# A change to a kernel

A Trainium2 kernel in Tile. Each change is traced through the code before it is run; then its result is given, and at the end why.

## The inputs

From the reference program:

~~~python
D_MODEL = 1024
BATCH = 1
SEQ = 512
DEPTH = 2
N_HEADS = 4
HEAD_DIM = 64
BR_WIDTH = N_HEADS * HEAD_DIM
N_BRANCH = 5
N_MEM = 256
ROPE_THETA = 10000.0
EPS = 1e-6
Q_BLOCK = 128
DSA_TOPK_MAX = 256
IDX_HEADS = 4
IDX_DIM = 32
KV_LATENT = 128
NSA_KV_DIM = 64
CMP_LEN = 32
CMP_STRIDE = 16
CMP_HIDDEN = 128
SLC_BLOCK = 64
SLC_TOPN = 16
WINDOW = 512
FORCE_SCORE = 1e4
N_IN = sum(n for _, n in IN_LAYOUT)
kernel_name = 'gated_parallel_hybrid_trunk'
_drawn_inputs = setup_inputs
def setup_inputs(seed: int = 0) -> dict:
    key = jax.random.key(seed)
    ks = jax.random.split(key, 24)
    f32 = jnp.float32
    def nrm(k, shape, fan_in):
        return jax.random.normal(k, shape, f32) * fan_in ** -0.5
    def gain(k, shape):
        return 1.0 + 0.02 * jax.random.normal(k, shape, f32)
    return {
        'x': jax.random.normal(ks[0], (BATCH, SEQ, D_MODEL), f32),
        'mem': jax.random.normal(ks[1], (BATCH, N_MEM, D_MODEL), f32),
        'positions': jnp.broadcast_to(jnp.arange(SEQ, dtype=jnp.int32), (BATCH, SEQ)),
        'norm_g': gain(ks[2], (DEPTH, D_MODEL)),
        'w_in': nrm(ks[3], (DEPTH, D_MODEL, N_IN), D_MODEL),
        'kv_norm': gain(ks[4], (DEPTH, KV_LATENT)),
        'w_uk': nrm(ks[5], (DEPTH, KV_LATENT, BR_WIDTH), KV_LATENT),
        'w_uv': nrm(ks[6], (DEPTH, KV_LATENT, BR_WIDTH), KV_LATENT),
        'fox_bias': jnp.linspace(1.0, 4.0, N_HEADS, dtype=f32)[None, :] + 0.1 * jax.random.normal(ks[7], (DEPTH, N_HEADS), f32),
        'nsa_pe_k': 0.1 * jax.random.normal(ks[8], (DEPTH, CMP_LEN, NSA_KV_DIM), f32),
        'nsa_pe_v': 0.1 * jax.random.normal(ks[9], (DEPTH, CMP_LEN, NSA_KV_DIM), f32),
        'nsa_wc1_k': nrm(ks[10], (DEPTH, CMP_LEN * NSA_KV_DIM, CMP_HIDDEN), CMP_LEN * NSA_KV_DIM),
        'nsa_wc2_k': nrm(ks[11], (DEPTH, CMP_HIDDEN, NSA_KV_DIM), CMP_HIDDEN),
        'nsa_wc1_v': nrm(ks[12], (DEPTH, CMP_LEN * NSA_KV_DIM, CMP_HIDDEN), CMP_LEN * NSA_KV_DIM),
        'nsa_wc2_v': nrm(ks[13], (DEPTH, CMP_HIDDEN, NSA_KV_DIM), CMP_HIDDEN),
        'mem_norm': gain(ks[14], (DEPTH, D_MODEL)),
        'w_mem_kv': nrm(ks[15], (DEPTH, D_MODEL, 2 * BR_WIDTH), D_MODEL),
        'w_branch': nrm(ks[16], (DEPTH, N_BRANCH, BR_WIDTH, D_MODEL), BR_WIDTH),
        'w_out': nrm(ks[17], (DEPTH, D_MODEL, D_MODEL), D_MODEL),
        'final_norm': gain(ks[18], (D_MODEL,)),
    }
def setup_inputs(seed=0):
    import zlib
    import numpy as np
    out = dict(_drawn_inputs(seed))
    spreads = {}
    factors = {'norm_g': 3.679,
     'kv_norm': 8.0,
     'nsa_pe_k': 8.0,
     'nsa_pe_v': 4.06,
     'mem_norm': 8.0,
     'final_norm': 2.911}
    for name, (base, spread) in spreads.items():
        noise = np.random.default_rng([zlib.crc32(name.encode()), seed]).standard_normal(out[name].shape)
        drawn = base * np.exp(spread * noise) if base else spread * noise
        out[name] = jnp.asarray(drawn.astype(out[name].dtype))
    for name, factor in factors.items():
        out[name] = (out[name] * factor).astype(out[name].dtype)
    return out
~~~

## The kernel

This version passes the check below. Parts that the changes do not touch are left out, as marked.

~~~python
from contextlib import ExitStack, nullcontext
from types import SimpleNamespace
import numpy as np
import concourse.bass as bass
import concourse.tile as tile
from concourse import mybir
from concourse._compat import with_exitstack
F32 = mybir.dt.float32
F32R = mybir.dt.float32r
BF16 = mybir.dt.bfloat16
I32 = mybir.dt.int32
AF = mybir.ActivationFunctionType
OP = mybir.AluOpType
AX = mybir.AxisListType
PSUM = bass.MemoryType.PSUM
L = 2
D = 1024
T = 512
KT = 8
NB = 4
NM = 256
EPS = 1e-6
NEG = -1e30
REPL = -3e38
NST = 23
IN_LAYOUT = (
    ('dsa_q', 256), ('dsa_ckv', 128), ('idx_q', 128), ('idx_k', 32), ('idx_w', 4), ('dsa_z', 256),
    ('fox_q', 256), ('fox_k', 256), ('fox_v', 256), ('fox_f', 4), ('fox_z', 256),
    ('sb_q', 256), ('sb_k', 256), ('sb_v', 256), ('sb_z', 256),
    ('nsa_q', 256), ('nsa_kc', 64), ('nsa_vc', 64), ('nsa_ks', 64), ('nsa_vs', 64),
    ('nsa_kw', 64), ('nsa_vw', 64), ('nsa_g', 12), ('nsa_z', 256),
    ('mem_q', 256), ('mem_z', 256), ('merge', 5120),
)
OFF = {}
# ... lines 35 to 38 left out
FOXF, IDX_W, GATES = 96, 100, 104
def _tiles():
    t = {}
    a = np.arange
    def c(name, idx):
        return OFF[name] + np.asarray(idx)
# ... lines 45 to 61 left out
    for p in range(2):
        for n in ('sb_q', 'sb_k', 'sb_v', 'fox_q', 'fox_k', 'fox_v', 'mem_q', 'dsa_q', 'nsa_q', 'dsa_z', 'fox_z', 'sb_z', 'nsa_z', 'mem_z'):
            t[n, p] = c(n, 128 * p + a(128))
    for n in range(5):
        for m in range(8):
            t['merge', n, m] = c('merge', n * 1024 + m * 128 + a(128))
    return t
PAIRS = [('v2', 'iq'), ('k1', 'k2')]
PAIRS += [(('sb_q', 0), ('sb_k', 0)), (('sb_q', 1), ('sb_k', 1))]
PAIRS += [('ckv', 'v1'), (('dsa_q', 0), ('dsa_q', 1)), (('nsa_q', 0), ('nsa_q', 1))]
PAIRS += [(('fox_q', 0), ('fox_k', 0)), (('fox_q', 1), ('fox_k', 1)), (('mem_q', 0), ('mem_q', 1))]
PAIRS += [((z, 0), (z, 1)) for z in ('dsa_z', 'fox_z', 'sb_z', 'nsa_z', 'mem_z')]
PAIRS += [(('merge', n, 2 * m), ('merge', n, 2 * m + 1)) for n in range(5) for m in range(4)]
VTOK = ['sb_v', 'fox_v']
CH = {}
# ... lines 77 to 82 left out
NCH = len(CH)
V_NG, V_MG, V_KV, V_FB, V_PK, V_PV, V_L = 0, 8, 16, 17, 18, 34, 50
V_FIN = 2 * V_L
V_INV, V_OQ, V_OK, V_BD = (V_FIN + i for i in range(8, 12))
V_N = V_BD + 12
# ... lines 88 to 96 left out
        def cols(idx):
            o = np.zeros((KT, 128, 128), f)
            ok = idx >= 0
            o[:, :, ok] = w3[:, :, idx[ok]]
            return o.transpose(1, 0, 2)
# ... lines 102 to 165 left out
def trunk(ctx: ExitStack, tc: tile.TileContext, xt, memt, pos, wall, small, vec, ca, cb, out, dbg=None):
    nc = tc.nc
    dep_info = mybir.DependencyInfo(mybir.DependencyClass.NoSync, mybir.DependencyReason.DATA)
    def after(ins, *earlier):
        for e in earlier:
            if e is not None:
                tc.add_manual_dep(ins.ins, e.ins.name, dep_info, reason="issue order")
    def pool(name, bufs=1, **kw):
        return ctx.enter_context(tc.tile_pool(name=name, bufs=bufs, **kw))
    const = pool("const")
    big = pool("big")
    wts = pool("wts")
# ... lines 178 to 180 left out
    ps = pool("ps", space=PSUM)
    dr = pool("dr", space=bass.MemoryType.DRAM)
    def slot(name, dt=F32, shape=(128, 512)):
        return st.tile(list(shape), dt, name=name, tag="st")
    def bank(name, tag, shape=(128, 512)):
        return ps.tile(list(shape), F32, name=name, tag=tag, bufs={"pj": 3, "S": 2, "T": 3}[tag])
    xs = big.tile([128, KT, T], F32, name="x0", tag="xa")
    posi = slot("posi", I32)
    VEC = const.tile([128, V_N], F32, name="VEC")
# ... lines 190 to 194 left out
    CA = const.tile([128, 896], F32, name="CA")
    nc.sync.dma_start(CA, ca)
    ident = CA[:, 0:128]
    MB = CA[:, 128:640]
# ... lines 199 to 201 left out
    def vcol(c, n=1):
        return VEC[:, c:c + n]
    ones1 = const.tile([128, 1], F32, name="ones1")
    nc.vector.memset(ones1, 1.0)
    identb = const.tile([128, 128], BF16, name="identb")
    sbm = const.tile([128, 256], BF16, name="sbm")
    ntri = const.tile([128, 128], F32R, name="ntri")
    nones = const.tile([128, 128], F32R, name="nones")
    def cast_constants():
        cbs = st.tile([128, 512], F32, name="cbs", tag="st")
        nc.sync.dma_start(cbs, cb[:, 0:512])
        nc.scalar.activation(identb, ident, AF.Copy)
        nc.scalar.activation(sbm, cbs[:, 0:256], AF.Copy)
        nc.scalar.activation(ntri, cbs[:, 256:384], AF.Copy)
        nc.scalar.activation(nones, cbs[:, 384:512], AF.Copy)
    def mm(out_, lhsT, rhs, start, stop, **kw):
        return nc.tensor.matmul(out_, lhsT, rhs, start=start, stop=stop, **kw)
    def mm3(out_, whi, wlo, rhi, rlo, start, stop):
        mm(out_, whi, rhi, start, False)
        mm(out_, whi, rlo, False, False)
        return mm(out_, wlo, rhi, False, stop)
    def split(raw, hi, lo, scale=None):
        if scale is None:
            nc.scalar.activation(hi, raw, AF.Copy)
            nc.vector.tensor_sub(lo, raw, hi.bitcast(F32))
        else:
            nc.scalar.activation(hi, raw, AF.Copy, scale=scale)
            nc.vector.scalar_tensor_tensor(lo, raw, scale, hi.bitcast(F32), op0=OP.mult, op1=OP.subtract)
    def load(l, key, half):
        with early():
            r = wts.tile([128, 1024], F32, name="wraw", tag="raw", bufs=2)
            nc.sync.dma_start(r, wall[l, CH[key], :, 1024 * half:1024 * half + 1024])
        return r
    def wload(l, key, half):
        r = load(l, key, half)
        with early():
            hi = wts.tile([128, 1024], F32R, name="whi", tag="whi", bufs=3)
            lo = wts.tile([128, 1024], F32R, name="wlo", tag="wlo", bufs=3)
            split(r, hi, lo)
        return hi, lo
    prio = [3000]
    def early():
        return tc.high_priority(offset=prio[0]) if prio[0] else nullcontext()
    def rsqrt4(ss, n, cols):
        v = sm.tile([128, 4], F32, name="rs_v")[:, :cols]
        nc.vector.tensor_scalar(v, ss, 1.0 / n, EPS, op0=OP.mult, op1=OP.add)
        a = sm.tile([128, 4], I32, name="rs_a")[:, :cols]
        nc.vector.tensor_scalar(a, v.bitcast(I32), 1, None, op0=OP.logical_shift_right)
        b = sm.tile([128, 4], I32, name="rs_b")[:, :cols]
        nc.vector.tensor_scalar(b, a, -1.0, 1597463007.0, op0=OP.mult, op1=OP.add)
        y = b.bitcast(F32)
        for _ in range(3):
            t1 = sm.tile([128, 4], F32, name="rs_t")[:, :cols]
            nc.vector.scalar_tensor_tensor(t1, y, -0.5, y, op0=OP.mult, op1=OP.mult)
            t2 = sm.tile([128, 4], F32, name="rs_u")[:, :cols]
            nc.vector.tensor_mul(t2, t1, v)
            y2 = sm.tile([128, 4], F32, name="rs_y")[:, :cols]
            nc.vector.scalar_tensor_tensor(y2, t2, 1.5, y, op0=OP.add, op1=OP.mult)
            y = y2
        return y
    def rowb(cols_ap, n):
        p = bank("rowb", "T")
        for i in range(n):
            nc.tensor.transpose(p[:, 128 * i:128 * i + 128], cols_ap[:, i:i + 1].to_broadcast([128, 128]), ident)
        return p
    def sumsq(tiles, n):
        p = bank("ssq", "T")[:, :4]
        last = None
        for k, sq in enumerate(tiles):
            for i in range(n):
                m = mm(p[:, i:i + 1], sq[:, 128 * i:128 * i + 128], ones1, last is None, k == len(tiles) - 1, skip_group_check=True)
                after(m, last)
                last = m
        return p[:, :n]
    def squares(xs):
        a = None
        for x in xs:
            s = slot("sq")[:, :x.shape[1]]
            nc.scalar.activation(s, x, AF.Square)
            if a is None:
                a = s
            else:
                nc.vector.tensor_add(a, a, s)
        return a
    def rows_sb(p, n, name):
        r = slot(name)[:, :n]
        nc.scalar.activation(r, p[:, :n], AF.Copy)
        return r
    def rotary_tables():
        posf = slot("posf")
        nc.vector.tensor_copy(posf, posi)
        TWO_PI = 6.283185307179586
# ... lines 294 to 296 left out
        MAGIC = 12582912.0
# ... lines 298 to 308 left out
        tabs.cosQ = const.tile([128, T], F32, name="cosQ")
        tabs.sinQ = const.tile([128, T], F32, name="sinQ")
        tabs.rot = dr.tile([128, 2, T], F32, name="rot")
# ... lines 312 to 315 left out
    def memory_rows():
        rmem = const.tile([128, NM], F32, name="rmem")
        memp = [slot("memx", shape=(128, 2, NM)) for _ in range(4)]
        for j in range(4):
            nc.sync.dma_start(memp[j], memt[:, 2 * j:2 * j + 2])
        y = rsqrt4(sumsq([squares([memp[k // 2][:, k % 2] for k in range(KT)])], 2), D, 2)
        nc.scalar.activation(rmem, rowb(y, 2)[:, :NM], AF.Copy)
        tabs.rmem = rmem
        yield
    state = {"tanh": [], "ln": [], "set": None, "set2": None, "lnphase": False}
    def lnexp(*a, **k):
        i = nc.scalar.activation(*a, **k)
        after(i, state["set"])
        state["ln"].append(i)
        return i
    def tanh(*a, **k):
        i = nc.scalar.activation(*a, **k)
        after(i, state["set2"])
        state["tanh"].append(i)
        return i
    def ln_phase():
        s1 = nc.scalar.preload_act_table_set("natural_log_exp_and_others")
        after(s1, *state["tanh"])
        state.update(tanh=[], ln=[], set=s1, set2=None, lnphase=True)
    def tanh_phase():
        s2 = nc.scalar.preload_act_table_set("exp_and_others")
        after(s2, *state["ln"])
        state.update(set2=s2, lnphase=False)
    def gate(o, x):
        if state["lnphase"]:
            lnexp(o, x, AF.Exp, scale=-1.0)
            lnexp(o, o, AF.Ln, bias=ones1)
            lnexp(o, o, AF.Exp, scale=-1.0)
            return 2.0, OP.mult
        tanh(o, x, AF.Tanh, scale=0.5)
        return 1.0, OP.add
    def gated(out_, x, y):
        g = wk.tile([128, T], F32, name="G", tag="G", bufs=3)[:x.shape[0], :x.shape[1]]
        c, op = gate(g, x)
        nc.vector.scalar_tensor_tensor(out_, g, c, y, op0=op, op1=OP.mult)
    def rope(p):
        sw = slot("sw")
        for r in range(0, 128, 64):
            a, b = slice(r, r + 32), slice(r + 32, r + 64)
            nc.scalar.activation(sw[a], p[b], AF.Copy)
            nc.scalar.activation(sw[b], p[a], AF.Copy)
        t1 = slot("rt1")
        nc.vector.tensor_mul(t1, p, tabs.cosQ)
        nc.vector.tensor_mul(sw, sw, tabs.sinQ)
        nc.vector.tensor_add(t1, t1, sw)
        return t1
    def rope_index(x, r, cosI, sinI):
        p = bank("sw_p", "T")[r]
        mm(p, perm[r, r], x[r], True, True)
        t1 = slot("rt1")
        t2 = slot("rt2")
        nc.vector.tensor_mul(t1[r], x[r], cosI[r])
        nc.vector.tensor_mul(t2[r], p, sinI[r])
        nc.vector.tensor_add(t1[r], t1[r], t2[r])
        return t1
    f32 = lambda ap: ap.bitcast(F32)
    lower, upper = slice(0, 64), slice(64, 128)
    def low(o, raw, hi, scale):
        if scale is None:
            nc.vector.tensor_sub(o, raw, f32(hi))
        else:
            nc.vector.scalar_tensor_tensor(o, raw, scale, f32(hi), op0=OP.mult, op1=OP.subtract)
    def q_stack(r, scale=0.125):
        res = []
        for a, b in ((lower, upper), (upper, lower)):
            s = slot("Qs", F32R)
            nc.scalar.activation(s[a], r[a], AF.Copy, scale=scale)
            low(s[b], r[a], s[a], scale)
            res.append(s)
        return res
    def k_stack(r, outs, kl):
        for s, a, b in ((outs[0], lower, upper), (outs[1], upper, lower)):
            nc.scalar.activation(s[a], r[a], AF.Copy)
            nc.scalar.activation(s[b], r[a], AF.Copy)
            low(kl[a], r[a], s[a], None)
    def shared_k(r, a):
        b = upper if a is lower else lower
        s = slot("Ks", F32R)
        kl = slot("Kl", F32R)
        nc.scalar.activation(s[a], r[a], AF.Copy)
        nc.scalar.activation(s[b], r[a], AF.Copy)
        low(kl[a], r[a], s[a], None)
        low(kl[b], r[a], s[a], None)
        return s, kl
    def hl(raw, scale=None, n=T):
        hi = slot("hi", F32R)[:, :n]
        lo = slot("lo", F32R)[:, :n]
        split(raw, hi, lo, scale)
        return hi, lo
    def qk(out_, Q, Ks, Kl, e, qs, ks, stop=True):
        r = slice(64 * e, 64 * e + 64)
        a = mm(out_, Q[:, qs], Ks[:, ks], True, False)
        b = mm(out_, Q[r, qs], Kl[r, ks], False, stop)
        return a, b
    def proj(w, hh, n=T):
        whi, wlo = w
        p = bank("pj", "pj")[:, :n]
        for k in range(KT):
            mm3(p, whi[:, 128 * k:128 * k + 128], wlo[:, 128 * k:128 * k + 128], hh[0][:, k], hh[1][:, k], k == 0, k == KT - 1)
        return p
    def proj_tok(l, key, hh, ntok, o):
        w = [wload(l, key, 0), wload(l, key, 1)]
        for t in range(ntok):
            p = bank("pj", "pj")[:, :256]
            for k in range(KT):
                hi, lo = w[k // 4]
                c = slice(256 * (k % 4), 256 * (k % 4) + 256)
                ts = slice(128 * t, 128 * t + 128)
                mm(p, hh[0][:, k, ts], hi[:, c], k == 0, False)
                mm(p, hh[1][:, k, ts], hi[:, c], False, False)
                mm(p, hh[0][:, k, ts], lo[:, c], False, k == KT - 1)
            evac(o[:, t], p)
            yield
    cnt = [0]
    def evac(o, i):
        cnt[0] += 1
        if cnt[0] % 2:
            nc.scalar.activation(o, i, AF.Copy)
        else:
            nc.vector.tensor_copy(o, i)
    def softmax_p(S, n, mask, sums):
        P = wk.tile([128, T], F32, name="P", tag="P", bufs=3)[:, :n]
        nm = sm.tile([128, 1], F32, name="nm", bufs=6)
        nc.vector.tensor_tensor_reduce(P, S, mask, -1.0, 3e38, OP.add, OP.min, nm)
        nc.scalar.activation(P, P, AF.Exp, bias=nm, scale=-1.0, accum_out=sums)
        return P
    def transposed(P, nblk):
        pt = bank("pt", "T")
        for j in range(nblk):
            nc.tensor.transpose(pt[:, 128 * j:128 * j + 128], P[:, 128 * j:128 * j + 128], ident)
        o = wk.tile([128, T], F32, name="PT", tag="PT", bufs=3)[:, :128 * nblk]
        evac(o, pt[:, :128 * nblk])
        return o
    def pv(Y, pr, e, V, PT, nblk, last):
        for j in range(nblk):
            m = mm(Y[64 * e:64 * e + 64, pr], V(j), PT[:, 128 * j:128 * j + 128], j == 0, j == nblk - 1)
            if j == 0 and last.get(e) is not None:
                after(m, last[e])
        last[e] = m
    def causal_block(i, heads, sums, mask, V, res):
        n = 128 * (i + 1)
        Y, last = None, {}
        for h in range(4):
            S = bank("S", "S")
            heads(h, i, S[:, :max(n, 256)], slice(128 * i, 128 * i + 128), slice(0, max(n, 256)))
            P = softmax_p(S[:, :n], n, mask, sums[:, h:h + 1])
            PT = transposed(P, i + 1)
            if Y is None:
                Y = bank("Y", "T", (128, 2, 128))
# ... lines 470 to 473 left out
    def inv_sums(sums, n):
        r = sm.tile([128, 16], F32, name="rsum", bufs=3)[:, :n]
        nc.vector.tensor_scalar(r, sums, 1e-30, None, op0=OP.max)
        nc.vector.reciprocal(r, r)
        return r
    def head_rows(r, gate=None):
        rb_ = sm.tile([128, 4, 64], F32, name="rb_", bufs=1)
        rr = r[:, :, None].to_broadcast([128, 4, 64])
        if gate is None:
            nc.scalar.activation(rb_, rr, AF.Copy)
        else:
            nc.vector.tensor_mul(rb_, rr, gate[:, :, None].to_broadcast([128, 4, 64]))
        p = bank("hr", "T", (128, 2, 128))
        for pr in range(2):
            nc.tensor.transpose(p[:, pr], rb_[:, 2 * pr:2 * pr + 2].rearrange("p h d -> p (h d)"), ident)
        return p
    def finish_y(y, i, Yhl):
        c = slice(128 * i, 128 * i + 128)
        split(y, Yhl[0][:, :, c], Yhl[1][:, :, c])
    def y_tiles():
        a = wk.tile([128, 2, T], F32R, name="yhi", tag="yhi", bufs=2)
        b = wk.tile([128, 2, T], F32R, name="ylo", tag="ylo", bufs=2)
        return a, b
    def yt(name, bufs=2):
        return sm.tile([128, 2, 128], F32, name=name, bufs=bufs)
    def gated_y(i, Y, r, Z, Yhl):
        rows = head_rows(r)
        g = yt("g")
        nc.vector.tensor_mul(g, rows, Z[:, :, 128 * i:128 * i + 128])
        y = yt("y")
        nc.vector.tensor_mul(y, Y, g)
        finish_y(y, i, Yhl)
    xspill = dr.tile([128, KT, T], F32, name="xspill")
    tabs = SimpleNamespace()
    def run(gen):
        for _ in gen:
            pass
    def weave(*gens):
        live = [[0.0, 1.0 / n, k, g] for k, (g, n) in enumerate(gens)]
        while live:
            w = min(live, key=lambda x: (x[0], x[2]))
            w[0] += w[1]
            if next(w[3], "end") == "end":
                live.remove(w)
    def chain(*gens):
        for g in gens:
            yield from g
    def layer(l, xs, ssq):
        vo = l * V_L
        lv = SimpleNamespace()
        def norm():
            lv.wsm = wk.tile([128, 704], F32, name="wsm", tag="wsm", bufs=1)
            nc.sync.dma_start(lv.wsm, small[l])
            rb = rows_sb(rowb(rsqrt4(ssq, D, 4), 4), T, "rb")
            h_hi = big.tile([128, KT, T], F32R, name="h_hi", tag="hhi")
            h_lo = big.tile([128, KT, T], F32R, name="h_lo", tag="hlo")
            for k in range(KT):
                hr = slot("hr")
                nc.vector.scalar_tensor_tensor(hr, xs[:, k], vcol(vo + V_NG + k), rb, op0=OP.mult, op1=OP.mult)
                split(hr, h_hi[:, k], h_lo[:, k])
            lv.hh = (h_hi, h_lo)
        def pj(key, half=0):
            return proj(wload(l, key, half), lv.hh)
        def silu2(key, res):
            Z = wk.tile([128, 2, T], F32, name="Z", tag="Z", bufs=2)
            res.append(Z)
            for p in range(2):
                z = pj((key, 0), p)
                gated(Z[:, p], z, z)
                yield
        def merge(b, Yhl, first=False, last=False):
            for half in range(2):
                wb = wload(l, f'wb{b}', half)
                for m in range(4 * half, 4 * half + 4):
                    gp = pj(('merge', b, 2 * (m // 2)), m % 2)
                    G = wk.tile([128, T], F32, name="G", tag="G", bufs=3)
                    gc, gop = gate(G, gp)
                    p = bank("pj", "pj")
                    for k in range(2):
                        c = slice(512 * k + 128 * (m % 4), 512 * k + 128 * (m % 4) + 128)
                        mm3(p, wb[0][:, c], wb[1][:, c], Yhl[0][:, k], Yhl[1][:, k], k == 0, k == 1)
                    acc = lv.acc[:, m]
                    if first:
                        nc.vector.scalar_tensor_tensor(acc, G, gc, p, op0=gop, op1=OP.mult)
                    else:
                        pr = wk.tile([128, T], F32, name="prod", tag="prod", bufs=2)
                        nc.vector.scalar_tensor_tensor(pr, G, gc, p, op0=gop, op1=OP.mult)
                        nc.vector.tensor_add(acc, acc, pr)
                    if last:
                        g = slot("g_hi", F32R), slot("g_lo", F32R)
                        split(acc, *g)
                        lv.g.append(g)
                    yield
        def small_proj():
# ... lines 568 to 570 left out
            for k, o in enumerate((cosI, sinI)):
                nc.sync.dma_start(o, bass.AP(tensor=rot.tensor, offset=rot[0:1, k].offset, ap=[[0, 4], [64 * T, 2], [4 * T, 16], [1, T]]))
            p = pj('v2')
            lv.v2 = slot("v2")
            nc.scalar.activation(lv.v2, p, AF.Copy)
            yield
            iq = slot("iq")
            nc.scalar.activation(iq, pj('v2', 1), AF.Copy)
            lv.smt = sm.tile([128, NB, 32], F32, name="smt", bufs=1)
            pt = bank("smt_p", "T")
            for i in range(NB):
                nc.tensor.transpose(pt[:, 32 * i:32 * i + 32], lv.v2[fr, 128 * i:128 * i + 128], ident[fr, fr])
            nc.vector.tensor_copy(lv.smt, pt[:, :128].rearrange("p (i c) -> p i c", c=32))
            lv.wI = sm.tile([128, NB, 4], F32, name="wI", bufs=1)
# ... lines 585 to 594 left out
            nc.scalar.activation(khi[r], kr[r], AF.Copy)
            for c in (64, 96):
                nc.vector.tensor_sub(Ki[c:c + 32], kr[r], f32(khi[r]))
            qr = rope_index(iq, slice(0, 128), cosI, sinI)
            qhi = slot("qhi", F32R)
            nc.scalar.activation(qhi, qr, AF.Copy)
            yield
            a = {i: wk.tile([128, 128 * (i + 1)], F32, name=f"score{i}", tag=f"score{i}", bufs=1) for i in range(1, NB)}
            for h in range(4):
                Qi = slot("Qi", F32R)
                r = slice(32 * h, 32 * h + 32)
                for c in (0, 64):
                    nc.scalar.activation(Qi[c:c + 32], qr[r], AF.Copy)
                    nc.vector.tensor_sub(Qi[c + 32:c + 64], qr[r], f32(qhi[r]))
                for i in range(1, NB):
                    n = 128 * (i + 1)
                    S = bank("S", "S")[:, :n]
                    mm(S, Qi[:, 128 * i:128 * i + 128], Ki[:, 0:n], True, True)
                    if h == 0:
                        nc.vector.tensor_scalar(a[i], S, 0.0, lv.wI[:, i, 0:1], op0=OP.max, op1=OP.mult)
                    else:
                        R = wk.tile([128, T], F32, name="R", tag="P", bufs=3)[:, :n]
                        nc.scalar.activation(R, S, AF.Relu)
                        nc.vector.scalar_tensor_tensor(a[i], R, lv.wI[:, i, h:h + 1], a[i], op0=OP.mult, op1=OP.add)
                yield
            for i in range(1, NB):
                nc.vector.tensor_add(a[i][:, 128 * i:], a[i][:, 128 * i:], tri)
            lv.work = a
            lv.sel_mask = [tri]
        fr = slice(96, 128)
        def forget_gates():
            u = slot("fu")
            nc.vector.tensor_scalar(u[fr], lv.v2[fr], VEC[fr, vo + V_FB:vo + V_FB + 1], None, op0=OP.add)
            fe = slot("fe")
            nc.scalar.activation(fe[fr], u[fr], AF.Abs)
            lnexp(fe[fr], fe[fr], AF.Exp, scale=-1.0)
            lnexp(fe[fr], fe[fr], AF.Ln, bias=ones1[fr])
            nc.vector.scalar_tensor_tensor(u[fr], u[fr], 0.0, fe[fr], op0=OP.min, op1=OP.subtract)
            nc.vector.memset(fe[fr], 1.0)
            nc.vector.tensor_tensor_scan(lv.v2[fr], fe[fr], u[fr], 0.0, OP.mult, OP.add)
        def forget_rows():
            chi = slot("chi", F32R)
            clo = slot("clo", F32R)
            split(lv.v2[fr], chi[fr], clo[fr])
            cbt = slot("cbt")
            nc.sync.dma_start(cbt[fr], cb[fr, 512:1024])
            sel = slot("sel", F32R)
            nc.scalar.activation(sel[fr], cbt[fr], AF.Copy)
            lv.FE = []
            for k, oc in ((0, V_OQ), (2, V_OK)):
                p = bank("fox_e", "pj")
                mm(p, sel[fr, 128 * k:128 * k + 128], chi[fr], True, False)
                mm(p, sel[fr, 128 * k + 128:128 * k + 256], clo[fr], False, True)
                e_ = slot("FE", F32R)
                nc.vector.tensor_scalar(e_, p, vcol(oc), None, op0=OP.add)
                lv.FE.append(e_)
        def topk():
            for r in range(16):
                for i in range(1, NB):
                    m8 = sm.tile([128, 8], F32, name="m8", bufs=4)
                    nc.vector.max(m8, lv.work[i])
                    nc.vector.match_replace(lv.work[i], m8, lv.work[i], REPL)
                    yield
            for i in range(1, NB):
                nc.vector.tensor_scalar(lv.work[i], lv.work[i], -2e38, NEG, op0=OP.is_ge, op1=OP.mult)
                lv.sel_mask.append(lv.work[i])
                yield
        def qk_pair(qkey, pr, Q, K, Kl):
            Q += q_stack(pj((qkey, pr)))
            yield
            p = pj((qkey, pr), 1)
            kk = [slot("Ks", F32R) for _ in range(3)]
            k_stack(p, kk, kk[2])
            K += kk[:2]
            Kl.append(kk[2])
            yield
        def sb_pair(pr):
            yield from qk_pair('sb_q', pr, lv.QC, lv.KC, lv.KlC)
        def sb_v():
            lv.VC = wk.tile([128, NB, 256], F32, name="VC", tag="v", bufs=1)
            yield from proj_tok(l, 'sb_v', lv.hh, NB, lv.VC)
        def sb_attn(pr):
            SPW = [512, 384, 256, 256]
            if pr == 0:
                sp = big.tile([128, 6, T], F32R, name="sp", tag="xa")
                lv.SP = [[sp[:, 2 * min(j, 2) + s, 256 * (j == 3):256 * (j == 3) + SPW[j]] for s in range(2)] for j in range(4)]
                for s in range(2):
                    nc.vector.memset(f32(lv.SP[3][s][:, 0:128]), 0.0)
            SP = lv.SP
            Y = None
            for e in range(2):
                h = 2 * pr + e
                r = slice(64 * e, 64 * e + 64)
                for j in (3, 2, 1, 0):
                    n = SPW[j]
                    q0 = T - n
                    w = T - 128 * j
                    z = bank("sbz", "S" if j % 2 else "T")[:, :n]
                    ks = slice(128 * j, 128 * j + 128)
                    mm(z, lv.KC[h][:, ks], lv.QC[h][:, q0:], True, False)
                    mm(z, lv.KlC[pr][r, ks], lv.QC[h][r, q0:], False, False)
                    mw = n - w + 128
                    mm(z[:, :mw], identb, sbm[:, 256 - mw:], False, True)
                    zw = z[:, n - w:]
                    t = wk.tile([128, T], F32, name="sp_t", tag="P", bufs=3)[:, :w]
                    nc.scalar.activation(t, zw, AF.Abs)
                    lnexp(t, t, AF.Exp, scale=-1.0)
                    lnexp(t, t, AF.Ln, bias=ones1)
                    nc.vector.scalar_tensor_tensor(t, zw, 0.0, t, op0=OP.max, op1=OP.add)
                    shi, slo = (x[:, n - w:] for x in SP[j])
                    nc.vector.tensor_copy(shi, t)
                    nc.vector.tensor_sub(slo, t, f32(shi))
                    for jj in range(3, j - 1, -1):
                        nn = SPW[jj]
                        lhs = ntri if jj == j else nones
                        for s in range(2):
                            mm(z[:, n - nn:], lhs, SP[jj][s], False, jj == j and s == 1,
                               skip_group_check=True)
                    a = wk.tile([128, T], F32, name="sb_a", tag="PT", bufs=3)[:, :w]
                    lnexp(a, zw, AF.Exp)
                    if Y is None:
                        Y = bank("Yc", "T")
                    mm(Y[64 * e:64 * e + 64, 128 * j:], lv.VC[:, j, 64 * h:64 * h + 64], a, j == 3, j == 0, skip_group_check=True)
                    yield
            if pr == 0:
                lv.YC = y_tiles()
            y = slot("yC")
            nc.vector.tensor_mul(y, Y, lv.ZC[0][:, pr])
            split(y, lv.YC[0][:, pr], lv.YC[1][:, pr])
        def dsa_proj():
            p = pj('ckv')
            ck = slot("ck")
            nc.scalar.activation(ck, p, AF.Copy)
            csq = slot("csq")
            nc.scalar.activation(csq, ck, AF.Square)
            yield
            y = rsqrt4(sumsq([csq], 4), 128, 4)
            lv.QA, lv.KA, lv.KlA = [], [], []
            for pr in range(2):
                lv.QA += q_stack(rope(pj(('dsa_q', 0), pr)))
                yield
            rows = rowb(y, 4)
            nc.vector.scalar_tensor_tensor(ck, ck, vcol(vo + V_KV), rows, op0=OP.mult, op1=OP.mult)
            ch, cl = hl(ck)
            yield
            uhi = wts.tile([128, 512], F32R, name="uhi", tag="whi", bufs=3)
            ulo = wts.tile([128, 512], F32R, name="ulo", tag="wlo", bufs=3)
            split(lv.wsm[:, 0:512], uhi, ulo)
            for pr in range(2):
                p = bank("pj", "pj")
                c = slice(128 * pr, 128 * pr + 128)
                mm3(p, uhi[:, c], ulo[:, c], ch, cl, True, True)
                kk = [slot("Ks", F32R) for _ in range(3)]
                k_stack(rope(p), kk, kk[2])
                lv.KA += kk[:2]
                lv.KlA.append(kk[2])
            lv.VA = wk.tile([128, NB, 256], F32, name="VA", tag="v", bufs=1)
            for t in range(NB):
                p = bank("pj", "pj")[:, :256]
                ts = slice(128 * t, 128 * t + 128)
                mm(p, ch[:, ts], uhi[:, 256:], True, False)
                mm(p, cl[:, ts], uhi[:, 256:], False, False)
                mm(p, ch[:, ts], ulo[:, 256:], False, True)
                evac(lv.VA[:, t], p)
            yield
        def dsa_attn():
            lv.YA = y_tiles()
            for i in range(NB):
                sums = sm.tile([128, 4], F32, name="sumsA", bufs=3)
                res = []
                yield from causal_block(i, lambda h, i_, o, qs, ks: qk(o, lv.QA[h], lv.KA[h], lv.KlA[h // 2], h % 2, qs, ks), sums,
                                        lv.sel_mask[i], lambda h, j: lv.VA[:, j, 64 * h:64 * h + 64], res)
                gated_y(i, res[0], inv_sums(sums, 4), lv.ZA[0], lv.YA)
            if dbg is not None:
                dump(nc, dbg, l, 0, lv.YA)
        def nsa_proj():
            kr = rope(pj('k1'))
            yield
            XK = slot("XK")
            XV = slot("XV")
            for X, src in ((XK, kr), (XV, lv.v2)):
                nc.scalar.activation(X[0:64], src[0:64], AF.Copy)
                nc.scalar.activation(X[64:128, 0:T - 1], src[0:64, 1:T], AF.Copy)
            lv.KS = shared_k(kr, upper)
            xbs = []
            for X, pc in ((XK, V_PK), (XV, V_PV)):
                xb = slot("xb", shape=(128, 16, 32))
                nc.vector.memset(xb[:, :, 31:32], 0.0)
                src = bass.AP(tensor=X.tensor, offset=X.offset, ap=[X.ap[0], [2, 16], [16, 31]])
                nc.vector.tensor_add(xb[:, :, 0:31], src, vcol(vo + pc, 16)[:, :, None].to_broadcast([128, 16, 31]))
                xbs.append(xb)
            lv.KW = shared_k(rope(pj('k1', 1)), lower)
            yield
            p = pj('ckv', 1)
            vraw = slot("vraw")
            nc.scalar.activation(vraw, p, AF.Copy)
            hid = bank("hid", "pj")[0:64, :128]
            for c, key in enumerate(('wc1k', 'wc1v')):
                for half in range(2):
                    r = load(l, key, half)
                    for m in range(8):
                        mm(hid[32 * c:32 * c + 32], xbs[c][:, 8 * half + m], r[:, 128 * m:128 * m + 128],
                           half == 0 and m == 0, half == 1 and m == 7)
            ht = sm.tile([64, 128], F32, name="ht", bufs=1)
            gated(ht, hid, hid)
            yield
            pt = bank("vt", "T")
            for j in range(NB):
                nc.tensor.transpose(pt[:, 128 * j:128 * j + 128], vraw[:, 128 * j:128 * j + 128], ident)
            lv.VSW = slot("VSW")
            nc.vector.tensor_copy(lv.VSW, pt)
            qr = [rope(pj(('nsa_q', 0)))]
            lv.QD = q_stack(qr[0])
            yield
            hp = bank("hidT", "T")[:, :64]
            nc.tensor.transpose(hp, ht, ident[0:64, 0:64])
            hT = sm.tile([128, 32 * 5], F32, name="hT", bufs=1)
            nc.scalar.activation(hT[:, 0:32], hp[:, 0:32], AF.Copy, scale=0.5)
            nc.vector.tensor_scalar(hT[:, 32:160].rearrange("p (r n) -> p r n", n=32), hp[:, None, 32:64].to_broadcast([128, 4, 32]),
                                    0.5, None, op0=OP.mult)
            qr.append(rope(pj(('nsa_q', 0), 1)))
            lv.QD += q_stack(qr[1])
            yield
            kcb = []
            kp = bank("kcp", "T")[:, :32]
            mm(kp, lv.wsm[:, 512:640], hT[:, 0:32], True, True)
            for pr in range(2):
                kb = sm.tile([128, 4, 32], F32, name=f"kcb{pr}", bufs=1)
                nc.vector.scalar_tensor_tensor(kb, kp[:, None, :].to_broadcast([128, 4, 32]), 0.125,
                                               vcol(V_BD + 4 + 4 * pr, 4)[:, :, None].to_broadcast([128, 4, 32]), op0=OP.mult, op1=OP.mult)
                kcb.append(kb.rearrange("p a b -> p (a b)"))
            vp = bank("vcp", "T")[:, :64]
            mm(vp, hT[:, 32:160], lv.wsm[:, 640:704], True, True)
            vcb = sm.tile([128, 4, 64], F32, name="vcb", bufs=1)
            nc.vector.tensor_mul(vcb, vp[:, None, :].to_broadcast([128, 4, 64]), vcol(V_BD, 4)[:, :, None].to_broadcast([128, 4, 64]))
            Sc = bank("Sc", "S")
            for pr in range(2):
                mm(Sc, kcb[pr], qr[pr], pr == 0, pr == 1)
            ST = slot("ST")
            evac(ST, Sc)
            yield
            Sp = bank("Sp", "S", (128, NB, 4, 32))
            for i in range(NB):
                nc.tensor.transpose(Sp[:, i], ST[:, 128 * i:128 * i + 128], ident)
            lc = slot("lc", shape=(128, NB, 4, 32))
            nc.vector.tensor_add(lc, Sp, cmpM.rearrange("p (i n) -> p i n", n=32)[:, :, None, :].to_broadcast([128, NB, 4, 32]))
            mx = sm.tile([128, 16], F32, name="mx", bufs=1)
            lcf = lc.rearrange("p i h n -> p (i h) n")
            nc.vector.tensor_reduce(mx, lcf, AX.X, OP.max)
            nc.vector.tensor_scalar(mx, mx, -1e25, None, op0=OP.max)
            nc.vector.tensor_sub(lcf, lcf, mx[:, :, None].to_broadcast([128, 16, 32]))
            nc.scalar.activation(lcf, lcf, AF.Exp)
            csum = sm.tile([128, 16], F32, name="csum", bufs=1)
            nc.vector.tensor_reduce(csum, lcf, AX.X, OP.add)
            rc = inv_sums(csum, 16)
            lv.gt = sm.tile([128, NB, 12], F32, name="gt", bufs=1)
            gc, gop = gate(lv.gt, lv.smt[:, :, GATES - 96:GATES - 84])
            nc.vector.tensor_scalar(lv.gt, lv.gt, gc, 0.5, op0=gop, op1=OP.mult)
            rg = sm.tile([128, NB, 4], F32, name="rg", bufs=1)
            nc.vector.tensor_mul(rg, rc.rearrange("p (i h) -> p i h", h=4), lv.gt[:, :, 0:4])
            nc.vector.tensor_mul(lcf, lcf, rg.rearrange("p i h -> p (i h)")[:, :, None].to_broadcast([128, 16, 32]))
            yield
            pc_ = bank("pcT", "T")
            for i in range(NB):
                nc.tensor.transpose(pc_[:, 128 * i:128 * i + 128], lc[:, i].rearrange("p h n -> p (h n)"), ident)
            PC = slot("PC")
            evac(PC, pc_)
            lv.PC, lv.vcb = PC, vcb.rearrange("p h d -> p (h d)")
            yield
        def nsa_attn():
            lv.YD = y_tiles()
            for i in range(NB):
                parts = []
                for b, (Kk, vo_) in enumerate(((lv.KS, 0), (lv.KW, 64))):
                    sums = sm.tile([128, 4], F32, name="sumsD", bufs=4)
                    res = []
                    yield from causal_block(i, lambda h, i_, o, qs, ks: qk(o, lv.QD[h], Kk[0], Kk[1], h % 2, qs, ks), sums,
                                            MB[:, 384 - 128 * i:], lambda h, j: lv.VSW[:, 128 * j + vo_:128 * j + vo_ + 64], res)
                    rows = head_rows(inv_sums(sums, 4), lv.gt[:, i, 4 + 4 * b:8 + 4 * b])
                    rs_ = yt("rs_", 1)
                    nc.scalar.activation(rs_, rows, AF.Copy)
                    o_ = yt("od")
                    nc.vector.tensor_mul(o_, res[0], rs_)
                    parts.append(o_)
                c = slice(128 * i, 128 * i + 128)
                oc = bank("oc", "T", (128, 2, 128))
                for pr in range(2):
                    mm(oc[:, pr], lv.vcb[:, 128 * pr:128 * pr + 128], lv.PC[:, c], True, True)
                nc.vector.tensor_add(parts[0], parts[0], parts[1])
                nc.vector.tensor_add(parts[0], parts[0], oc)
                y = yt("y")
                nc.vector.tensor_mul(y, parts[0], lv.ZD[0][:, :, c])
                finish_y(y, i, lv.YD)
            if dbg is not None:
                dump(nc, dbg, l, 3, lv.YD)
        def fox_proj():
            lv.QB, lv.KB, lv.KlB = [], [], []
            for pr in range(2):
                yield from qk_pair('fox_q', pr, lv.QB, lv.KB, lv.KlB)
            lv.VB = wk.tile([128, NB, 256], F32, name="VB", tag="v", bufs=1)
            yield from proj_tok(l, 'fox_v', lv.hh, NB, lv.VB)
            forget_rows()
        def fox_s(h, i, o, qs, ks):
            qk(o, lv.QB[h], lv.KB[h], lv.KlB[h // 2], h % 2, qs, ks, stop=False)
            mm(o, lv.FE[0][32 * h:32 * h + 4, qs], lv.FE[1][32 * h:32 * h + 4, ks], False, True)
        def fox_attn():
            lv.YB = y_tiles()
            for i in range(NB):
                sums = sm.tile([128, 4], F32, name="sumsB", bufs=3)
                res = []
                yield from causal_block(i, fox_s, sums, MB[:, 384 - 128 * i:], lambda h, j: lv.VB[:, j, 64 * h:64 * h + 64], res)
                gated_y(i, res[0], inv_sums(sums, 4), lv.ZB[0], lv.YB)
            if dbg is not None:
                dump(nc, dbg, l, 1, lv.YB)
        def mem_proj():
            m = [y_tiles() for _ in range(2)]
            mh = [[m[k // 4][c].rearrange("p a (b n) -> p (a b) n", n=NM)[:, k % 4] for k in range(KT)] for c in range(2)]
            for j in range(2):
                mx_ = wts.tile([128, 4, NM], F32, name="mraw", tag="raw", bufs=2)
                nc.sync.dma_start(mx_, memt[:, 4 * j:4 * j + 4])
                for i in range(4):
                    k = 4 * j + i
                    nc.vector.scalar_tensor_tensor(mx_[:, i], mx_[:, i], vcol(vo + V_MG + k), tabs.rmem, op0=OP.mult, op1=OP.mult)
                    split(mx_[:, i], mh[0][k], mh[1][k])
            class Rows:
                def __init__(self, t):
                    self.t = t
                def __getitem__(self, key):
                    return self.t[key[1]] if len(key) == 2 else self.t[key[1]][:, key[2]]
            mh = [Rows(t) for t in mh]
            lv.KE = []
            KlE = slot("KlE", F32R, (128, 2, NM))
            lv.KlE = [KlE[:, 0], KlE[:, 1]]
            for pr in range(2):
                p = proj(wload(l, 'memk', pr), mh, NM)
                ke = slot("KE", F32R, (128, 2, NM))
                k_stack(p, (ke[:, 0], ke[:, 1]), KlE[:, pr])
                lv.KE += [ke[:, 0], ke[:, 1]]
                yield
            lv.VE = slot("VE", shape=(128, 2, 256))
            yield from proj_tok(l, 'memv', mh, 2, lv.VE)
        def memq_proj():
            lv.QE = []
            for pr in range(2):
                lv.QE += q_stack(pj(('mem_q', 0), pr))
                yield
        def mem_attn():
            lv.YE = y_tiles()
            for i in range(NB):
                sums = sm.tile([128, 4], F32, name="sumsE", bufs=3)
                Y = None
                qs = slice(128 * i, 128 * i + 128)
                last = {}
                for pr in range(2):
                    P = wk.tile([128, T], F32, name="P", tag="P", bufs=3)
                    for e in range(2):
                        h = 2 * pr + e
                        S = bank("S", "S")[:, :NM]
                        qk(S, lv.QE[h], lv.KE[h], lv.KlE[pr], e, qs, slice(0, NM))
                        nm = sm.tile([128, 1], F32, name="nm", bufs=6)
                        nc.vector.tensor_reduce(nm, S, AX.X, OP.max, negate=True)
                        nc.scalar.activation(P[:, NM * e:NM * e + NM], S, AF.Exp, bias=nm, accum_out=sums[:, h:h + 1])
                    PT = transposed(P, 4)
                    if Y is None:
                        Y = bank("Y", "T", (128, 2, 128))
                    for e in range(2):
                        h = 2 * pr + e
                        pv(Y, pr, e, lambda j: lv.VE[:, j, 64 * h:64 * h + 64], PT[:, NM * e:NM * e + NM], 2, last)
                    if pr == 0:
                        yield
                gated_y(i, Y, inv_sums(sums, 4), lv.ZE[0], lv.YE)
                yield
            if dbg is not None:
                dump(nc, dbg, l, 4, lv.YE)
        def out_proj():
            class Rows:
                def __init__(self, part):
                    self.part = part
                def __getitem__(self, key):
                    return lv.g[key[1]][self.part]
            gg = (Rows(0), Rows(1))
            xn = big.tile([128, KT, T], F32, name="xn", tag="xa")
            def tiles():
                for m in range(KT):
                    xo = slot("xo")
                    nc.sync.dma_start(xo, (xt if l == 0 else xspill)[:, m])
                    p = proj(wload(l, f'wo{m // 2}', m % 2), gg)
                    nc.vector.scalar_tensor_tensor(xn[:, m], p, 0.25, xo, op0=OP.mult, op1=OP.add)
                    if l + 1 < L:
                        nc.sync.dma_start(xspill[:, m], xn[:, m])
                    yield xn[:, m]
            return xn, sumsq([squares(tiles())], 4)
        lv.ZA, lv.ZB, lv.ZC, lv.ZD, lv.ZE, lv.g = [], [], [], [], [], []
        lv.QC, lv.KC, lv.KlC = [], [], []
        prio[0] = 3000 if l else 0
        if l:
            run(mem_proj())
        norm()
        prio[0] = 3000 if l else 0
        if l == 0:
            weave((chain(sb_pair(0), sb_v()), 6), (chain(tabg, memory_rows()), 4))
            cast_constants()
            prio[0] = 3000
        else:
            run(chain(sb_pair(0), sb_v()))
        ln_phase()
        ixp = small_proj()
        weave((sb_attn(0), 8), (chain(silu2('sb_z', lv.ZC), mem_proj() if l == 0 else (), take(ixp, 2), sb_pair(1)), 12 if l == 0 else 6))
        tk = topk()
        nsa = nsa_proj()
        weave((sb_attn(1), 8), (chain(memq_proj(), ixp, silu2('mem_z', lv.ZE), take(nsa, 2)), 12))
        tanh_phase()
        lv.acc = big.tile([128, KT, T], F32, name="acc", tag="xa")
        weave((mem_attn(), 8), (chain(merge(2, lv.YC, first=True), nsa, silu2('nsa_z', lv.ZD)), 17), (take(tk, 18), 18))
        weave((nsa_attn(), 32), (chain(merge(4, lv.YE), dsa_proj(), silu2('dsa_z', lv.ZA)), 15), (tk, 36))
        weave((dsa_attn(), 16), (chain(merge(3, lv.YD), fox_proj(), silu2('fox_z', lv.ZB)), 18))
        weave((fox_attn(), 16), (merge(0, lv.YA), 8))
        run(merge(1, lv.YB, last=True))
        return out_proj()
    def take(gen, n):
        for _ in range(n):
            yield next(gen)
    def lazy(f):
        yield from f()
    tabg = rotary_tables()
    run(take(tabg, 2))
    ssq = sumsq([squares([xs[:, k] for k in range(KT)])], 4)
    for l in range(L):
        xs, ssq = layer(l, xs, ssq)
    rb = rows_sb(rowb(rsqrt4(ssq, D, 4), 4), T, "rb")
    for k in range(KT):
        o = slot("o")
        nc.vector.scalar_tensor_tensor(o, xs[:, k], vcol(V_FIN + k), rb, op0=OP.mult, op1=OP.mult)
        nc.sync.dma_start(out[:, k], o)
def dump(nc, dbg, l, n, Yhl):
    nc.sync.dma_start(dbg[l, n, 0], Yhl[0].bitcast(F32))
    nc.sync.dma_start(dbg[l, n, 1], Yhl[1].bitcast(F32))
_INS = ['xt', 'memt', 'pos', 'wall', 'small', 'vec', 'ca', 'cb']
def kernel(**inputs):
    import concourse.bacc as _bacc
    from concourse.bass_utils import run_bass_kernel_spmd as _run
    nc = _bacc.Bacc("TRN2", target_bir_lowering=False, num_devices=1)
    laid = _layout(**{k: np.asarray(v) for k, v in inputs.items()})
    arrays, args = {}, []
    for name in _INS:
        a = laid[name]
        arrays[f"in_{name}_dram"] = a
        args.append(nc.dram_tensor(f"in_{name}_dram", a.shape, mybir.dt.from_np(a.dtype), kind="ExternalInput").ap())
    o = nc.dram_tensor("out_0_dram", (128, KT, T), F32, kind="ExternalOutput").ap()
    with tile.TileContext(nc) as tc:
        trunk(tc, *args, o)
    r = _run(nc, [arrays], core_ids=[0])
    got = np.asarray(r.results[0]["out_0_dram"])
    return np.ascontiguousarray(got.transpose(1, 0, 2).reshape(D, T).T[None])
~~~

## The check

Each version is built for the chip and then run in the instruction-level simulator with its race detector on. The run must end, and the outputs must be finite and agree with the reference within bounds. A version can fail by a data race, a semaphore race, a deadlock, NaN or inf, wrong values, a read of memory that it has not written, or a refusal by the build. The simulator fills memory that was never written with NaN and refuses most reads of bytes that still belong to an earlier tile. Tile gives a tile its slot at its first write; tiles of one tag take their slots in the order in which the code first writes them, while other ready work may be reordered; a deadlock over slots is found when the kernel is built. The race detector takes semaphore waits and drains, with what follows from them, as order. Queue order serves between TensorE's matmuls and transposes, except in the row-tile case below; on another engine it does not order a compute instruction's write after an earlier compute instruction's read, whatever the distance. It also counts as data races, when nothing orders them, two engines on one PSUM bank and 32-partition quadrant, reads included; two matmuls from different row tiles of one tiling mode into one bank and quadrant; and two Pool instructions in which different Q7 cores both read or both write the same 16 partitions, the cores being counted from each operand's start partition. A wait on an engine's compute instruction covers its earlier compute instructions. Most reads of SBUF or PSUM bytes last written under another tensor's name are refused, padding included.

## Change 1, to the kernel above

~~~diff
--- before.py
+++ after.py
@@ -730,13 +730,15 @@
             yield
             y = rsqrt4(sumsq([csq], 4), 128, 4)
             lv.QA, lv.KA, lv.KlA = [], [], []
-            for pr in range(2):
-                lv.QA += q_stack(rope(pj(('dsa_q', 0), pr)))
-                yield
+            lv.QA += q_stack(rope(pj(('dsa_q', 0))))
             rows = rowb(y, 4)
             nc.vector.scalar_tensor_tensor(ck, ck, vcol(vo + V_KV), rows, op0=OP.mult, op1=OP.mult)
             ch, cl = hl(ck)
             yield
+            lv.QA += q_stack(rope(pj(('dsa_q', 0), 1)))
+            yield
+            za = silu2('dsa_z', lv.ZA)
+            yield next(za)
             uhi = wts.tile([128, 512], F32R, name="uhi", tag="whi", bufs=3)
             ulo = wts.tile([128, 512], F32R, name="ulo", tag="wlo", bufs=3)
             split(lv.wsm[:, 0:512], uhi, ulo)
@@ -757,6 +759,7 @@
                 mm(p, ch[:, ts], ulo[:, 256:], False, True)
                 evac(lv.VA[:, t], p)
             yield
+            yield next(za)
         def dsa_attn():
             lv.YA = y_tiles()
             for i in range(NB):
@@ -1005,9 +1008,9 @@
         weave((sb_attn(1), 8), (chain(memq_proj(), ixp, silu2('mem_z', lv.ZE), take(nsa, 2)), 12))
         tanh_phase()
         lv.acc = big.tile([128, KT, T], F32, name="acc", tag="xa")
-        weave((mem_attn(), 8), (chain(merge(2, lv.YC, first=True), nsa, silu2('nsa_z', lv.ZD)), 17), (take(tk, 18), 18))
-        weave((nsa_attn(), 32), (chain(merge(4, lv.YE), dsa_proj(), silu2('dsa_z', lv.ZA)), 15), (tk, 36))
-        weave((dsa_attn(), 16), (chain(merge(3, lv.YD), fox_proj(), silu2('fox_z', lv.ZB)), 18))
+        weave((mem_attn(), 8), (merge(2, lv.YC, first=True), 8), (chain(nsa, silu2('nsa_z', lv.ZD)), 9), (take(tk, 18), 18))
+        weave((nsa_attn(), 32), (merge(4, lv.YE), 8), (dsa_proj(), 7), (tk, 36))
+        weave((dsa_attn(), 16), (merge(3, lv.YD), 8), (chain(fox_proj(), silu2('fox_z', lv.ZB)), 10))
         weave((fox_attn(), 16), (merge(0, lv.YA), 8))
         run(merge(1, lv.YB, last=True))
         return out_proj()
~~~

### Trace

1. The diff, in order.
   - `dsa_proj`, first hunk: the two `dsa_q` rope/`q_stack` steps now stand around `rows`/`hl(ck)`. `silu2('dsa_z', lv.ZA)` becomes generator `za`, and its first step runs before `uhi`/`ulo`. Tags touched: st, pj, T, whi, wlo, raw, G, Z.
   - `dsa_proj`, second hunk: the second step of `za` comes after the `VA` loop.
   - First weave: `merge(2)` runs beside `chain(nsa, silu2('nsa_z'))` instead of in front of it.
   - Second weave: `merge(4)` runs beside `dsa_proj()`, and the separate `silu2('dsa_z')` is gone.
   - Third weave: `merge(3)` (8) runs beside `chain(fox_proj(), silu2('fox_z'))` (10). Tags that meet there include pj (3 banks), whi (3), wlo (3), raw (2), G (3), v (1), Z (2).
   - `causal_block` and `small_proj` are partly left out, as is the pool line that sets the st count. Nothing below rests on them.

2. Is `ZA` complete before `dsa_attn` reads it? `silu2` appends `Z` and writes `Z[:, 0]` on its first `next`, then `Z[:, 1]` on its second. `dsa_proj` makes both calls, `yield next(za)` twice. The weave compares the result with "end", and None differs from it. The second weave drains all its generators before `dsa_attn` is traced, so `lv.ZA[0]` has both halves.

3. Does tag Z (2 buffers) still turn over? First writes go ZC, ZE, ZD, ZA, ZB. ZD takes the buffer of ZC, whose last reader is `sb_attn(1)`. ZA takes that of ZE, last read in `mem_attn`, one weave earlier. ZB takes that of ZD, last read in `nsa_attn`. No reader of an older Z waits for a newer one, so the tag is sound.

4. Are the moved `dsa_proj` values still in order? `y` comes from `sumsq([csq], 4)` before both uses. `ch, cl` are written by `hl(ck)` before the `mm3` with `uhi`. `rows` is one T bank, read by the next Vector instruction. The data dependencies hold.

5. First and second weaves: how many whi tiles live across a yield? `merge` writes `wb = wload(...)` once per half and reads it in four steps, m=4·half to 4·half+3. Each step also makes one gate weight in `pj(('merge', ...))`, used only in that step. The `pj` calls of `nsa_proj` and of `silu2` are used within one step. `uhi` is written and last read between two yields. So only `wb` lasts, and two of the three whi buffers stay available to short-lived tiles. `wc1k`/`wc1v` use `load` only, which takes raw. These two weaves show no whi cycle.

6. Third weave: what does `fox_proj` hold? After four `qk_pair` steps it enters `proj_tok(l, 'fox_v', ...)`. That begins `w = [wload(l, key, 0), wload(l, key, 1)]`: two whi and two wlo tiles, w0 and w1. Every t reads both through `hi, lo = w[k // 4]`, and each t ends with `yield`. They are therefore live from t=0 to t=3. With `wb` of `merge(3)`, the long-lived tiles number 2 + 1 = 3, exactly `bufs=3`.

7. Do the steps really interleave there? The weave picks the smallest (time, index). `merge` advances by 1/8, so m=0..7 fall at 0, 0.125, 0.25, 0.375, 0.5, 0.625, 0.75, 0.875. The chain advances by 1/10: `qk_pair` steps at 0, 0.1, 0.2, 0.3, then t=0 at 0.4, t=1 at 0.5, t=2 at 0.6, t=3 at 0.7. At 0.5 `merge` has index 1 and the chain index 2, so m=4 goes first. The written order is m=3 (0.375), t=0 (0.4), m=4 (0.5), t=1 (0.5), t=2 (0.6), m=5 (0.625), t=3 (0.7).

8. whi at that point. The first half's `wb` ends its reads in m=3, so at t=0 w0 and w1 can take two buffers. Step m=4 opens half 1: `wb = wload(l, 'wb3', 1)` takes the third. Then `pj(('merge', 3, 4), 0)` calls `wload` again for a fourth tile, here X. Its first write, the `split` into `hi`, needs a release among:
   - w0 and w1, last read by the matmuls of t=3;
   - `wb`, last read by the `mm3` of m=7.

9. Could t=1 to t=3 simply run ahead of X and free w0 and w1? They are traced after m=4, but ready work may be reordered, so the question turns on their other tile. Each t writes `p = bank("pj", "pj")[:, :256]`. The pj first writes are in code order: t=0's `p`, m=4's `gp` (in `proj`), m=4's branch `p`, t=1's `p`. Tiles of one tag are first written in that order. The first write of `gp` is `mm3(p, whi..., ...)`, which reads X. So t=1's first matmul must follow a matmul that needs X.

10. The cycle is closed: X waits for w0 or w1 (after t=3) or `wb` (after m=7). t=3 follows t=1, whose bank follows `gp` of m=4, which reads X. The branch through m=7 is no way out: its `gp` is also behind m=4's in the pj order. wlo has the same three buffers and the same cycle.

11. Do `early()` or free pj banks break it? `tc.high_priority` raises the priority of the loads and splits, but creates no fourth buffer. A free pj bank does not let t=1's tile pass `gp` in its tag. Before the change, the chain ran all of `merge(3)` before `fox_proj`, so no `wb` was alive beside w0 and w1; this hunk removes that separation.

12. Tag v, 1 buffer: VB's first write waits for VA, last read by the end of `dsa_attn`. That attention uses S and T banks in its printed lines, with no merge weight, so this is a delay and adds no second cycle.

13. Weighing: Z, the reordered `dsa_proj` and the first two weaves close. The third weave puts m=4 of `merge(3)` between t=0 and t=1 of `fox_v`, with three long-lived whi tiles in three buffers and a fourth demanded ahead of the bank that would free them. It already occurs in layer 0 and depends on no timing, only on tag order. The forecast is a deadlock over slots, found when the kernel is built, before any value is computed.

Verdict before the run: it deadlocks (chance of passing: 4 in 100).

### Result

The version deadlocked.

~~~text
DeadlockException: Deadlock detected!
Tile wraw_4676 (needed by I-4677, InstDMACopy from kernel.py::233) is waiting for a slot of tag 'raw' of pool 'wts' (bufs=2); all of that tag's slots are held by wraw_4430, wraw_4557.
Tile whi_4432 (needed by I-4434, InstActivation from kernel.py::225) is waiting for a slot of tag 'whi' (without tag= or offset=, a tile's tag is its name) of pool 'wts' (bufs=3); all of that tag's slots are held by whi_4342, whi_4348, whi_4426.
Tile S_4996 (needed by I-4997, InstMatmult from kernel.py::218) is waiting for a slot of tag 'S' (without tag= or offset=, a tile's tag is its name) of pool 'ps' (bufs=2); all of that tag's slots are held by S_4920, S_4983.
If the tiles on a line above must be live at the same time, raise bufs= for their tag or give some of them another tag.
  line 1047, in kernel: with tile.TileContext(nc) as tc:
~~~

## Trying a fix

Steps 6 to 10 found this fault. whi_4342 and whi_4348 are w0 and w1 of 'fox_v', whi_4426 is the second `wb` of merge(3), and whi_4432 is X. wraw_4430, which X's split reads, keeps one raw buffer. A repair must keep merge steps out from between the four token blocks.

~~~diff
--- before.py
+++ after.py
@@ -896,5 +896,5 @@
                 yield from qk_pair('fox_q', pr, lv.QB, lv.KB, lv.KlB)
             lv.VB = wk.tile([128, NB, 256], F32, name="VB", tag="v", bufs=1)
-            yield from proj_tok(l, 'fox_v', lv.hh, NB, lv.VB)
+            run(proj_tok(l, 'fox_v', lv.hh, NB, lv.VB))
             forget_rows()
         def fox_s(h, i, o, qs, ks):
~~~

The four token blocks now stand together at 0.4, after m=3 and before m=4, so w0 and w1 can be released without any later pj bank or weight. VB still waits for VA until `dsa_attn` ends, but that attention takes S and T banks and no pj bank or whi tile. No buffer is added. The remaining risk is a second cycle, in tag st or in layer 1, that the first one hid; the printed tag orders show none. Chance of passing: 86 in 100.

The patched version passed the check.

The run confirms that writing the `fox_v` token blocks without a yield removes the deadlock; the patched version was not run on a chip. The patch cures the fault. It gives up the turns of `merge(3)` and `dsa_attn` between those blocks, with `forget_rows` and the first `fox_z` step in the same turn. "A repair must keep merge steps out" is too strong: by the code a fourth whi and wlo buffer, space permitting, would also serve X; that repair was not run.

## Why change 1 failed

Tiles of one tag are first written in the order in which the code writes them, a rule that the stated check gives. So where the later reads of a tile live across a yield write banks of a tag that the generators woven between also use, the tile can be released only through banks that stand behind theirs. Before the change, `chain(merge(3, lv.YD), fox_proj(), ...)` wrote all of `merge(3)` first, so in code order no branch weight was alive beside the two `fox_v` weights.

On a chip. The build stops while the instructions are being ordered, so no program exists and nothing reaches a chip.

The trace in hindsight. The forecast was right. Steps 6 to 10 decided it, and recounted, the weave times, the live tiles and the bank order hold. Step 4 speaks of both uses of `y`, but `dsa_proj` uses it once, in `rowb(y, 4)`; its conclusion stands. The doubts about tag Z, the moved `dsa_proj` lines, the first two weaves and the single v buffer are settled for the check by the patched version, which keeps them. Step 13's placing in layer 0 fits the code, but the message does not name the layer. No deciding step rested on left-out lines.

To carry over. When generators that were chained are interleaved, count for each weight tag the tiles that stay live across a yield, add the next one requested, and check whether the steps that would free a buffer need a slot of any tag, here a PSUM bank, whose turn comes after that of a tile that the waiting request must fill first.
